# A change to a kernel

A Trainium2 kernel in raw Bass. Each change is traced through the code before it is run; then its result is given, and at the end why.

## The inputs

From the reference program:

~~~python
D_MODEL = 2048
BATCH = 1
SEQ = 256
DEPTH = 1
MEM_LEN = 256
MIX_W = D_MODEL
LRU_W = MIX_W // 4
LRU_BLOCKS = 4
LRU_CONV = 4
LRU_C = 8.0
ML_W = 3 * MIX_W // 8
ML_HEADS = 4
ML_DH = ML_W // ML_HEADS
ML_QKV_BLOCK = 4
ML_CONV = 4
ML_CHUNK = 128
MO_W = MIX_W - LRU_W - ML_W
MO_HEADS = 6
MO_DH = MO_W // MO_HEADS
MOBA_BLOCK = 256
MOBA_TOPK = 3
MOBA_Q_CHUNK = 16
XA_HEADS = 4
XA_DH = 128
XA_W = XA_HEADS * XA_DH
RMS_EPS = 1e-6
LN_EPS = 1e-5
NEG_INF = -1e30
SPLIT_SIZES = (LRU_W, LRU_W, ML_W, ML_W, ML_W, ML_HEADS, ML_HEADS, MO_W, MO_W, MO_W, MO_W)
IN_COLS = sum(SPLIT_SIZES)
SPLIT_POINTS = tuple(int(v) for v in np.cumsum(SPLIT_SIZES)[:-1])
DEPTH_2 = 2
GRID_W = 64
CTX_LEN = 256
N_MIXERS = 2
N_POOL_LAYERS = (DEPTH_2 + N_MIXERS - 1) // N_MIXERS
N_MLA_LAYERS = DEPTH_2 // N_MIXERS
POOL_WIDTH = D_MODEL
POOL_GROUPS = 4
POOL_GROUP_DIM = POOL_WIDTH // POOL_GROUPS
POOL_WINDOWS = (2, 4, 8, 16)
MLA_HEADS = 16
Q_LORA_RANK = 512
KV_LORA_RANK = 512
Q_BLOCK = 128
def setup_inputs(seed=0):
    out = dict(first_inputs(seed))
    for name, value in second_inputs(seed + 1).items():
        if name != "x":
            out[name + "_2"] = value
    return out
def setup_inputs(seed=0):
    import zlib
    import numpy as np
    out = dict(_drawn_inputs(seed))
    spreads = {}
    factors = {'mix_norm_g': 2.87,
     'lru_ba': 8.0,
     'lru_bx': 8.0,
     'ml_conv_b': 5.031,
     'ml_bi': 64.0,
     'ml_norm_g': 7.864,
     'xa_norm_g': 8.0,
     'mem_norm_g': 8.0,
     'ada_b_2': 3.274,
     'pool_b_grp_2': 8.0,
     'mla_q_norm_2': 3.429}
    for name, (base, spread) in spreads.items():
        noise = np.random.default_rng([zlib.crc32(name.encode()), seed]).standard_normal(out[name].shape)
        drawn = base * np.exp(spread * noise) if base else spread * noise
        out[name] = jnp.asarray(drawn.astype(out[name].dtype))
    for name, factor in factors.items():
        out[name] = (out[name] * factor).astype(out[name].dtype)
    return out
~~~

## The kernel

This version passes the check below. Parts that the changes do not touch are left out, as marked.

~~~python
from contextlib import ExitStack
import numpy as np
import concourse.bass as bass
from concourse import mybir
F32 = mybir.dt.float32
F32R = mybir.dt.float32r
ACT = mybir.ActivationFunctionType
ALU = mybir.AluOpType
AX = mybir.AxisListType
P = 128
T = 256
D = 2048
# ... lines 13 to 18 left out
class Product:
    def __init__(self, name, w, chunks, groups, tiles, seqs, kind, k_groups=1, stride=GW, width=None, pack=None,
                 half=0, src="xs", dest=None, col0=0, korder=None, banks=8, first=None):
# ... lines 22 to 24 left out
        self.tiles = tiles
# ... lines 26 to 30 left out
        self.half = half
# ... lines 32 to 40 left out
def plan(steps):
    chunk = tile = turn = 0
# ... lines 43 to 45 left out
    for p in steps:
# ... lines 47 to 51 left out
        p.bank, p.bank_wait = {}, {}
        if p.banks != banks:
            turn, banks = 0, p.banks
        if p.first is not None:
            turn = p.first
        for i in range(p.groups):
            for n in range(p.tiles):
# ... lines 59 to 65 left out
                bank = 2 * (i % 2) + n if p.kind == "token" else n if p.banks == 4 else RINGS[p.banks][turn % len(RINGS[p.banks])]
                turn += 1
# ... lines 68 to 78 left out
    place, at = {}, 0
# ... lines 80 to 87 left out
    of = {
        "mem_g": a["mem_norm_g"][0], "mix_g": a["mix_norm_g"][0], "c": a["c_2"][0], "c_ctx": a["c_ctx_2"],
        "lru_conv_w": a["lru_conv_w"][0], "xa_g": a["xa_norm_g"][0], "final_g": a["final_norm_g"],
        "pre0": a["pre_norm_2"][0], "ada_b0": a["ada_b_2"][0], "ada_b1": a["ada_b_2"][1], "pre1": a["pre_norm_2"][1],
        "post0": a["post_norm_2"][0], "post1": a["post_norm_2"][1], "pool_b": a["pool_b_grp_2"][0],
        "pool_s": a["pool_scale_2"][0], "ml_conv_w": a["ml_conv_w"][0], "ml_conv_b": a["ml_conv_b"][0],
# ... lines 94 to 118 left out
        assert self.order[key] == self.done, (key, self.order[key], self.done)
        ins.then_inc(self.sem, 1)
        if self.chain:
            self.chain.wait_ge(self.sem, self.done)
    def wait(self, eng, *key):
        eng.wait_ge(self.sem, self.order[key])
def build(nc, a, out):
    w_in, w_out = a["w_in"][0], a["w_out"][0]
    wq, wkv, wo = a["xa_wq"][0], a["xa_wkv"][0], a["xa_wo"][0]
    pw_in, pw_out = a["pool_w_in_2"][0], a["pool_w_out_2"][0]
    mw_in, mw_out, mw_uq, mw_ukv = a["mla_w_in_2"][0], a["mla_w_out_2"][0], a["mla_w_uq_2"][0], a["mla_w_ukv_2"][0]
    kv = Product("kv", wkv, 4, 2, 4, 1, "root1", half=1, dest=XAK, banks=5)
    win_a = Product("win_a", w_in, 4, 6, 4, 1, "root1", dest=LX)
    win_b = Product("win_b", w_in, 4, 1, 3, 1, "root1", dest=LX + 24, col0=6 * GW)
    win_c = Product("win_c", w_in, 4, 6, 4, 1, "root1", dest=MIXED, col0=3336, banks=4)
    mixa = Product("mixa", w_out, 2, 4, 4, 1, "add1", half=1, dest=0, korder=[0, 1], banks=2)
    mixo = Product("mixo", w_out, 2, 4, 4, 1, "add1", half=1, dest=0, korder=[2, 3], banks=2)
    xq = Product("xq", wq, 4, 1, 4, 1, "root1", dest=40, banks=5)
    xo = Product("xo", wo, 1, 4, 4, 1, "add1", src="ps", dest=0, banks=6)
    pu = [Product(f"pu{g}", pw_in, 4, 1, 4, 2, "copy2", dest=("pool_u", g), col0=g * GW, banks=6) for g in range(4)]
    pg = [Product(f"pg{g}", a["pool_w_grp_2"][0][g], 1, 1, 4, 2, "grp", src="ps", dest=("y", 4 * g), banks=6) for g in range(4)]
    pgate = [Product(f"pgate{g}", pw_in, 4, 1, 4, 2, "gate2", dest=("y", 4 * g), col0=D + g * GW, banks=6) for g in range(4)]
    po = Product("po", pw_out, 4, 4, 4, 2, "gain2", src="mixed", dest=("y", 0), korder=[3, 2, 1, 0], banks=6)
    ckv = Product("ckv", mw_in, 4, 1, 4, 2, "copy2", dest=("y", 4), col0=GW, banks=6)
    kr = Product("kr", mw_in, 4, 1, 1, 2, "copy2", dest=("kr", 0), col0=2 * GW, width=64, pack="twice", banks=6)
    cq = Product("cq", mw_in, 4, 1, 4, 1, "latent1", dest=[32, 34, 36, 38], korder=[3, 2, 1, 0], banks=6)
    GATES = [48 + 2 * k for k in range(8)] + [49 + 2 * k for k in range(8)]
    mg01 = Product("mg01", mw_in, 4, 2, 4, 1, "gate1", dest=GATES[0:8], col0=1088, korder=[3, 2, 1, 0], banks=6)
    mg2 = Product("mg2", mw_in, 4, 1, 4, 1, "gate1", dest=GATES[8:12], col0=1088 + 2 * GW, banks=6)
    mg3 = Product("mg3", mw_in, 4, 1, 4, 1, "gate1", dest=GATES[12:16], col0=1088 + 3 * GW, banks=6, first=2)
    Q_SETS = [[44, 45, 46], [71, 72, 73]]
    KV_SETS = [[32, 34, 36, 38], [40, 67, 42, 69]]
    uq = [Product(f"uq{j}", mw_uq, 1, 1, 3, 1, "copy1", half=1, width=384, pack="heads", col0=384 * j, dest=Q_SETS[j % 2], banks=4)
          for j in range(8)]
    ukv = [Product(f"ukv{j}", mw_ukv, 1, 1, 4, 2, "copy2", src="ps", col0=GW * j, dest=KV_SETS[j % 2], banks=4) for j in range(8)]
    mo = Product("mo", mw_out, 4, 4, 2, 1, "token", width=GW, banks=4)
    pool_chain = [pu[3], pu[2], pg[3], pu[1], pg[2], pu[0], pg[1], pgate[3], pg[0], pgate[2], pgate[1], pgate[0], po]
    products = [kv, win_a, win_b, win_c, mixa, mixo, xq, xo] + pool_chain + [cq, mg01, mg2, ckv, kr, mg3]
    for j in range(8):
        products += [uq[j], ukv[j]]
    products += [mo]
    plan(products)
    ada = {win_a: 1, po: 2}
    ada.update({p: 1 for p in pu})
    ada.update({p: 2 for p in pg + pgate + uq + ukv})
    SPARSE = {win_c: {divmod(c, 4): 2 for c in range(1, 24, 2)},
              mixa: {key: 2 for key in ((0, 0), (0, 1), (1, 1), (2, 0), (2, 1), (3, 1))},
              mixo: {(i, 1): 2 for i in range(4)},
              xq: {(0, 1): 2, (0, 3): 2}, xo: {(1, 0): 2, (3, 0): 2}}
    STRIP0, STRIP1, FIRST_ROWS = 24, 76, 64
    SPARSE[po] = {(i, j): 2 if (i, j) < (3, 2) else 0 for i in range(4) for j in range(4)}
    UNITS, unit = {}, 0
    for p in products:
        for key in [(p.name, i, j) for i in range(p.groups) for j in range(p.chunks)]:
            n = SPARSE[p].get(key[1:], 0) if p in SPARSE else ada.get(p, 0)
            UNITS[key] = list(range(unit, unit + n))
            unit += n
        if p is cq:
            assert unit == 160
    assert unit == 4 * 48
    ctx = ExitStack()
    with ctx:
        def sb(name, shape, dt=F32):
            return ctx.enter_context(nc.sbuf_tensor(name, shape, dt))
        def sem(name):
            return ctx.enter_context(nc.semaphore(name))
        all_steps = []
        def steps(name, order):
            st = Steps(sem(name), order)
            all_steps.append((name, st))
            return st
        BIG = sb("big", [P, NB, T])
        XS_AT = nc.sbuf_base
        XS = sb("operand", [P, KD, 2, 2 * T], F32R)
        PS_AT = nc.sbuf_base
        PS = sb("operand_small", [P, KC, 2, 2 * T], F32R)
        XSF = nc.alloc_sbuf_tensor_at("scratch", [P, KD, 2, 2 * T], F32, offset=XS_AT)
        PSF = nc.alloc_sbuf_tensor_at("scratch_small", [P, KC, 2, 2 * T], F32, offset=PS_AT)
        RAW = sb("raw", [P, 2, KC, GW])
        HI = sb("w_high", [P, 2, KC, GW], F32R)
        LO = sb("w_low", [P, 2, KC, GW], F32R)
        ARAW = sb("ada_raw", [P, 2, 2, GW])
        ACC = sb("ada_acc", [P, 2, GW])
        PICK = sb("row_picker", [P, 63])
        SUM4 = sb("strip_sum", [P, 24])
        PV = sb("vectors", [P, 3 * P])
        place = vector_places()
        V = {name: PV[:, place[name]:place[name] + n] for name, n in VECTORS}
        MODS = sb("modulations", [P, 6, KD])
        SC = sb("silu_c", [P, 2, KD])
        ident = sb("ident", [P, P])
        ones = sb("ones", [P, P])
        RST = sb("rstd", [P, T])
        small = sb("small", [P, 64])
        CQ_BIAS = sb("latent_query_bias", [P, 4])
        EPS = small[:, 60:61]
        EPSLN = small[:, 61:62]
        EPSSQ = small[:, 62:63]
        PB = [ctx.enter_context(nc.psum_tensor(f"bank{i}", [P, 512], F32)) for i in range(8)]
        raw_ready = [[sem(f"raw_ready{n}{h}") for h in range(2)] for n in range(2)]
        hi_ready, lo_ready, chunk_done, tile_done = sem("hi_ready"), sem("lo_ready"), sem("chunk_done"), sem("tile_done")
        dve_freed, act_freed = sem("bank_freed_dve"), sem("bank_freed_act")
        gate_ready, resid = sem("gate_ready"), sem("residual_step")
        ada_loaded = [sem("ada_loaded0"), sem("ada_loaded1")]
        ada_summed, rows_moved, rows_turned = sem("ada_summed"), sem("ada_rows_moved"), sem("ada_rows_turned")
        gate_rows_in = sem("gate_rows_in")
        ada_link = sem("ada_link")
        strips_done, strip_columns = sem("ada_strips_done"), sem("strip_columns")
        freed = {"dve": dve_freed, "act": act_freed}
        ident_in, blocks_in, mask_in, vec_in = [sem(n + "_in") for n in ("ident", "blockmask", "mlmask", "vectors")]
        mem_in, x_in, ctx_in = [[sem(f"{n}_in{q}") for q in range(4)] for n in ("mem", "x", "ctx")]
        ctx_rows_in = [sem(f"ctx_rows_in{h}") for h in range(2)]
        hf_ready, xh_ready, xs_ready = sem("normed"), sem("operand_high"), sem("operand_ready")
        out_done, md = sem("out_done"), sem("modulation_step")
        tile = lambda t: BIG[:, t, :]
        def spare(n):
            return XSF[:, n // 2, n % 2, T:2 * T]
        SMALL = PSF[:, :, :, :].rearrange("p k a t -> p (k a t)")
        blockmask, mlmask = spare(19)[:, 0:P], spare(19)[:, P:2 * P]
        block = ctx.enter_context(nc.Block())
        def sp_chunk(sp, p, i, j):
            c = p.chunk0 + p.chunks * i + j
            slot = c % 2
            cols = slice(p.col0 + p.stride * i, p.col0 + p.stride * i + p.width)
            for h in range(2):
                if c >= 2:
                    sp.wait_ge(lo_ready, 2 * (c - 2) + h + 1)
                row = (p.korder[j] * KC + 2 * h) * P
                src = p.w[row:row + 2 * P, cols].rearrange("(k p) n -> p k n", p=P)
                sp.dma_start(RAW[:, slot, 2 * h:2 * h + 2, 0:p.width], src).then_inc(raw_ready[slot][h], 16)
        def in_strips(u):
            return STRIP0 <= u < STRIP1
        def links(u):
            u -= max(0, min(u, STRIP1) - STRIP0)
            return 4 * u if u <= 160 - (STRIP1 - STRIP0) else 640 - 4 * (STRIP1 - STRIP0) + 2 * (u - 160 + STRIP1 - STRIP0)
        def sums_before(b):
            return min(b, -(-STRIP0 // 8)) + max(0, b - STRIP1 // 8)
        def sp_unit(sp, u):
            part, us = u % 8, u % 2
            if u >= 2 and in_strips(u - 2):
                sp.wait_ge(strips_done, (u - 2 - STRIP0) // 2 + 1)
            elif u >= 2:
                sp.wait_ge(ada_link, links(u - 1))
            layer, m = divmod(u // 8, 12)
            src = a["ada_w_2"][layer, 2 * part * P:2 * (part + 1) * P, GW * m:GW * (m + 1)]
            sp.dma_start(ARAW[:, us], src.rearrange("(k p) n -> p k n", p=P)).then_inc(ada_loaded[us], 16)
        def packed(p):
            if p.pack == "heads":
                def nope(buf, raw):
                    if raw:
                        return buf[:, :, 0:384].rearrange("p k (a n) -> p k a n", a=2)[:, :, :, 0:P]
                    return buf[:, :, 0:2 * P].rearrange("p k (a n) -> p k a n", a=2)
                def rope(buf, raw):
                    if raw:
                        return buf[:, :, 0:384].rearrange("p k (a n) -> p k a n", a=2)[:, :, :, P:P + 64]
                    return buf[:, :, 2 * P:3 * P].rearrange("p k (a n) -> p k a n", a=2)
                return [nope, rope]
            if p.pack == "twice":
                return [lambda buf, raw, r=r: buf[:, :, 0:64] if raw else buf[:, :, 64 * r:64 * r + 64] for r in range(2)]
            return [lambda buf, raw: buf[:, :, 0:p.width]]
        def act_high(act, p, i, j):
            c = p.chunk0 + p.chunks * i + j
            slot = c % 2
            for h in range(2):
                act.wait_ge(raw_ready[slot][h], 16 * (c // 2 + 1))
                if c >= 2:
                    act.wait_ge(chunk_done, 2 * (c - 2) + h + 1)
                ks = slice(2 * h, 2 * h + 2)
                for view in packed(p):
                    ins = nc.scalar.activation(view(HI[:, slot, ks, :], False), view(RAW[:, slot, ks, :], True), ACT.Copy)
                ins.then_inc(hi_ready, 1)
        def dve_low(dve, p, i, j):
            c = p.chunk0 + p.chunks * i + j
            slot = c % 2
            for h in range(2):
                dve.wait_ge(hi_ready, 2 * c + h + 1)
                ks = slice(2 * h, 2 * h + 2)
# ... lines 296 to 324 left out
        def act_evac(act, p, i, only=None):
            for n in range(p.tiles) if only is None else [only]:
                if p.kind == "copy1":
                    wait_tile(act, p, i, n)
                    nc.scalar.activation(dest_ap(p, i, n), PB[p.bank[i, n]][:, 0:T], ACT.Copy).then_inc(act_freed, 1)
                elif p.kind == "copy2":
# ... lines 331 to 338 left out
                    nc.scalar.activation(d, src, ACT.Copy).then_inc(act_freed, 1)
# ... lines 340 to 346 left out
                elif p.kind == "gain2":
# ... lines 348 to 351 left out
                    for q in range(2):
                        nc.scalar.activation(d[:, q * T:(q + 1) * T], bank[:, q * T:(q + 1) * T], ACT.Copy,
                                             scale=MODS[:, 4 + q, k:k + 1])
                    if k >= 3:
                        po_dve.wait(act, "s", k - 2)
                    nc.scalar.activation(ACC2 if k == 0 else SQ2[k % 2], bank[:, :], ACT.Square).then_inc(act_freed, 1)
                elif p.kind == "gate1":
                    wait_tile(act, p, i, n)
                    nc.scalar.activation(dest_ap(p, i, n), PB[p.bank[i, n]][:, 0:T], ACT.Sigmoid).then_inc(gate_ready, 1)
                elif p.kind == "gate2":
                    wait_tile(act, p, i, n)
                    if p is pgate[2]:
                        act.wait_ge(split_lo, splits["pp0"] + 4)
                    elif p is not pgate[3]:
                        act.wait_ge(resid, p.steps0 - 4 + n + 1)
                    nc.scalar.activation(GT(p, n), PB[p.bank[i, n]][:, :], ACT.Sigmoid).then_inc(gate_ready, 1)
        def dve_evac(dve, p, i, only=None):
            for n in range(p.tiles) if only is None else [only]:
                d = dest_ap(p, i, n)
                if p.kind == "sum1":
                    wait_tile(dve, p, i, n)
                    both = PB[p.bank[i, n]][:, :].rearrange("p (s t) -> p t s", s=2)
                    nc.vector.tensor_reduce(d, both, AX.X, ALU.add).then_inc(dve_freed, 1)
                if p.kind == "gate1":
                    dve.wait_ge(gate_ready, p.gate0 + p.tiles * i + n + 1)
                    nc.vector.tensor_tensor(d, d, PB[p.bank[i, n]][:, 0:T], ALU.mult).then_inc(dve_freed, 1)
                elif p.kind == "add1":
                    wait_tile(dve, p, i, n | 1 if p.banks == 2 else n)
                    nc.vector.tensor_tensor(d, own_half(p, PB[p.bank[i, n]], n), d, ALU.add).then_inc(dve_freed, 1)
                elif p.kind == "root1":
                    wait_tile(dve, p, i, n)
                    nc.vector.tensor_tensor(d, PB[p.bank[i, n]][:, 0:T], RM if p is kv else RST[:, :], ALU.mult).then_inc(dve_freed, 1)
                elif p.kind == "latent1":
                    wait_tile(dve, p, i, n)
                    bank = PB[p.bank[i, n]]
                    nc.vector.tensor_copy(CQ_BIAS[:, n:n + 1], bank[:, T:T + 1])
                    nc.vector.tensor_tensor(d, bank[:, 0:T], RX, ALU.mult).then_inc(dve_freed, 1)
                elif p.kind == "gate2":
                    dve.wait_ge(gate_ready, p.gate0 + n + 1)
                    nc.vector.tensor_tensor(GT(p, n), GT(p, n), PB[p.bank[i, n]][:, :], ALU.mult).then_inc(dve_freed, 1)
                    dve.wait_ge(dve_freed, p.free0 + n + 1)
                    nc.vector.tensor_tensor(d, GT(p, n), d, ALU.mult).then_inc(resid, 1)
        def dve_unit(dve, u):
            part, us = u % 8, u % 2
            dve.wait_ge(ada_loaded[us], 16 * (u // 2 + 1))
            if u == STRIP1:
                dve.wait_ge(strips_done, (STRIP1 - STRIP0) // 2)
            elif part == 0 and u >= 8:
                dve.wait_ge(ada_summed, sums_before(u // 8))
            sides = 2 if u < 160 else 1
            for k in range(2):
                for v in range(sides):
                    if (part == 0 or u == STRIP1) and k == 0:
                        ins = nc.vector.tensor_scalar(ACC[:, v], ARAW[:, us, k], SC[:, v, 2 * part:2 * part + 1], None, ALU.mult)
                    else:
                        dve.wait_ge(ada_link, links(u) + sides * k + v + 1 - sides)
                        ins = nc.vector.scalar_tensor_tensor(ACC[:, v], ARAW[:, us, k],
                                                             SC[:, v, 2 * part + k:2 * part + k + 1], ACC[:, v],
                                                             ALU.mult, ALU.add)
                    ins.then_inc(ada_link, 1)
        def dve_ada(dve, p, i, j):
            for u in UNITS[p.name, i, j]:
                if not in_strips(u):
                    dve_unit(dve, u)
        ZC = ACC[:, :, :].rearrange("p a t -> p (a t)")[:, 0:16 * 43].rearrange("p (k c) -> p k c", c=43)
        def dve_strip_columns(dve):
            dve.wait_ge(ada_summed, sums_before(STRIP0 // 8 + 1))
            dve.wait_ge(ident_in, 16)
            nc.vector.memset(ZC, 0.0).then_inc(strip_columns, 1)
            dve.wait_ge(strip_columns, 1)
            for v in range(2):
                nc.vector.tensor_copy(ZC[:, :, 11 + 12 * v:12 + 12 * v], SC[:, v, :].unsqueeze(2)).then_inc(strip_columns, 1)
            nc.vector.tensor_tensor(SUM4[:, :], ident[:, 0:24], ident[:, 32:56], ALU.add).then_inc(strip_columns, 1)
            for n in range(2):
                dve.wait_ge(strip_columns, 4 + n)
                nc.vector.tensor_tensor(SUM4[:, :], SUM4[:, :], ident[:, 64 + 32 * n:88 + 32 * n], ALU.add).then_inc(strip_columns, 1)
        def pe_strips(pe, u):
            if u == STRIP0:
                pe.wait_ge(strip_columns, 6)
            if u == FIRST_ROWS:
                pe.wait_ge(rows_moved, 1)
            for q in range(4):
                w, k = u + q // 2, q % 2
# ... lines 435 to 442 stand in the diff
            if b == STRIP1 // 8:
                pe.wait_ge(rows_moved, 1)
            if b == 12:
                pe.wait_ge(rows_moved, 2)
            m = b % 12
# ... lines 448 to 469 stand in the diff
        GATE_GAIN = [XSF[:, 12 + q, :, T:2 * T] for q in range(4)]
        gate_dve = steps("gate_rows_dve", [(x, q) for q in range(4) for x in ("b", "g")])
        def pool_gate_rows(pool):
            pool.wait_ge(chunk_done, 2 * (mg3.chunk0 + mg3.chunks))
            for q in range(4):
                bias = a["ada_b_2"][1:2, 2 * D + GW * q:2 * D + GW * (q + 1)]
                gain = a["post_norm_2"][1:2, GW * q:GW * (q + 1)]
                pool.dma_start(GATE_BIAS[q], halves(bias).to_broadcast([P, 2, T])).then_inc(gate_rows_in, 16)
                pool.dma_start(GATE_GAIN[q], halves(gain).to_broadcast([P, 2, T])).then_inc(gate_rows_in, 16)
        def dve_last_gates(dve, q):
            dve.wait_ge(ada_summed, sums_before(21 + q))
            if q == 0:
                dve.wait_ge(gate_rows_in, 16 * 8)
            gate_dve.inc(nc.vector.tensor_tensor(GATE[q], halves(PB[3][:, :]), GATE_BIAS[q], ALU.add), "b", q)
# ... lines 484 to 493 stand in the diff
            at = T * (n % 2) if p.banks == 2 else 0
            return bank[:, at:at + T]
        def pe_block(pe, p, i, j, n, k):
            slot = (p.chunk0 + p.chunks * i + j) % 2
            bank = PB[p.bank[i, n]]
            kk = p.korder[j] * KC + k
            hi, lo = HI[:, slot, k, n * P:(n + 1) * P], LO[:, slot, k, n * P:(n + 1) * P]
            first, last = j == 0 and k == 0, j == p.chunks - 1 and k == KC - 1
            if p.seqs == 1:
                x, out_ = (XS if p.src == "xs" else PS)[:, kk, :, p.half * T:(p.half + 1) * T], own_half(p, bank, n)
                first = first and not (p.banks == 2 and n % 2)
            elif p.src == "mixed":
                x, out_ = PS[:, kk - 12] if kk >= 12 else XS[:, kk], bank[:, :]
            else:
                x, out_ = (XS if p.src == "xs" else PS)[:, kk], bank[:, :]
            if p is cq:
                x, out_ = XS[:, kk, :, 0:T + 2], bank[:, 0:T + 2]
            if p.two_sums:
                pe.matmul(bank[:, :].rearrange("p (s t) -> p s t", s=2), hi, x, start=first, stop=False, skip_group_check=True)
            else:
                pe.matmul(out_, hi, x[:, 0, :], start=first, stop=False, skip_group_check=True)
                pe.matmul(out_, hi, x[:, 1, :], start=False, stop=False, skip_group_check=True)
            return pe.matmul(out_, lo, x[:, 0, :], start=False, stop=last, skip_group_check=True)
        def pe_bank(pe, p, i, n):
            if p.bank_wait[i, n]:
                pe.wait_ge(freed[p.bank_wait[i, n][0]], p.bank_wait[i, n][1])
        def pe_chunk(pe, p, i, j, slab=None):
            c = p.chunk0 + p.chunks * i + j
            for h in range(2):
                pe.wait_ge(lo_ready, 2 * c + h + 1)
                for n in range(p.tiles):
                    if j == 0 and h == 0:
                        pe_bank(pe, p, i, n)
                    for k in (2 * h, 2 * h + 1):
                        ins = pe_block(pe, p, i, j, n, k)
                    if n == p.tiles - 1:
                        ins.then_inc(chunk_done, 1)
                    elif h == 1 and j == p.chunks - 1:
                        ins.then_inc(tile_done, 1)
            if slab is not None:
                pe_modulation(pe, slab)
        def pe_modulation(pe, u):
            if in_strips(u):
                pe_strips(pe, u)
            else:
                pe_ada(pe, u // 8)
        def pe_half(pe, p, j, seq, tiles, last):
            c = p.chunk0 + j
            for h in range(2):
                pe.wait_ge(lo_ready, 2 * c + h + 1)
                for n in tiles:
                    if seq and h == 0 and j == 0:
                        pe_bank(pe, p, 0, n)
                    for k in (2 * h, 2 * h + 1):
                        slot, kk = c % 2, p.korder[j] * KC + k
                        hi, lo = HI[:, slot, k, n * P:(n + 1) * P], LO[:, slot, k, n * P:(n + 1) * P]
                        x, out_ = XS[:, kk, :, seq * T:(seq + 1) * T], PB[p.bank[0, n]][:, seq * T:(seq + 1) * T]
                        pe.matmul(out_, hi, x[:, 0, :], start=bool(seq) and k == 0 and j == 0, stop=False, skip_group_check=True)
                        pe.matmul(out_, hi, x[:, 1, :], start=False, stop=False, skip_group_check=True)
                        ins = pe.matmul(out_, lo, x[:, 0, :], start=False, stop=False, skip_group_check=True)
                if last and n == p.tiles - 1:
                    ins.then_inc(chunk_done, 1)
        def pe_tile(pe, p, n):
            if n == 0:
                pe.wait_ge(lo_ready, 2 * p.chunk0 + 1)
            pe_bank(pe, p, 0, n)
            for k in range(KC):
                if n == 0 and k == 2:
                    pe.wait_ge(lo_ready, 2 * p.chunk0 + 2)
                ins = pe_block(pe, p, 0, 0, n, k)
            if n == p.tiles - 1:
                ins.then_inc(chunk_done, 2)
            else:
                ins.then_inc(tile_done, 1)
        rs = gates = 0
        for p in products:
            if p.kind == "gate2":
                p.steps0, p.gate0 = rs, gates
                rs += p.tiles * p.groups
                gates += p.tiles
# ... lines 574 to 576 left out
        def slab_after(p, i, j):
            done = [u for u in UNITS[p.name, i, j] if (u % 2 == 0 if in_strips(u) else u % 8 == 7 or u == STRIP0 - 1)]
# ... lines 579 to 647 left out
        def act_norm_high(act, n, first=0, last=None):
            for k in range(first, n["nk"] if last is None else last):
                act.wait_ge(hf_ready, n["hf0"] + k + 1)
                if n["shift"] is None:
                    nc.scalar.activation(n["dst"](k, 0), hf_tile(n, k), ACT.Copy).then_inc(xh_ready, 1)
# ... lines 653 to 670 left out
        xs_dst = lambda half: (lambda k, part: XS[:, k, part, half * T:(half + 1) * T])
        ps_dst = lambda half: (lambda k, part: PS[:, k, part, half * T:(half + 1) * T])
# ... lines 673 to 688 left out
        RX, RY, RXC, RKV, RQ = tile(68), BIG[:, 76:78, :].rearrange("p a t -> p (a t)"), tile(76), \
            BIG[:, 20:22, :].rearrange("p a t -> p (a t)"), tile(22)
        own = {"pre0c": tile(76), "pre1": RX, "pre1c": RXC, "ckv": RKV[:, 0:T], "ckvc": RKV[:, T:2 * T], "cq": RQ}
        for name, n in norms.items():
            n["rst"] = own.get(name, RST[:, :])
        setup = steps("setup_dve", [("ones",), ("eps",), ("epsln",), ("epssq",), ("pick0",), ("pick1",), ("silu",)])
        sc_act = sem("silu_c_sigmoid")
        def dve_setup(dve):
# ... lines 697 to 700 left out
            setup.inc(nc.vector.memset(PICK[:, :], 0.0), "pick0")
            setup.wait(dve, "pick0")
            setup.inc(nc.vector.memset(PICK[:, 31:32], 1.0), "pick1")
# ... lines 704 to 711 left out
        operand_of = lambda half, q, part: XS[:, 4 * q:4 * q + 4, part, half * T:(half + 1) * T]
# ... lines 713 to 737 left out
        def act_front(act):
# ... lines 739 to 746 left out
            def channels_high(half, t0, gain, q, loaded, name):
                act.wait_ge(loaded[q], 16)
                for k in range(4):
                    ins = s(operand_of(half, q, 0)[:, k, :], tile(t0 + 4 * q + k), ACT.Copy,
# ... lines 751 to 793 left out
        def dve_front(dve):
# ... lines 795 to 797 left out
            def channels_low(half, t0, gain, q, high, name):
                front_act.wait(dve, high, q)
                for k in range(4):
                    ins = v.scalar_tensor_tensor(operand_of(half, q, 1)[:, k, :], tile(t0 + 4 * q + k),
                                                 V[gain][:, 4 * q + k:4 * q + k + 1],
                                                 operand_of(half, q, 0)[:, k, :].bitcast(F32), ALU.mult, ALU.subtract)
# ... lines 804 to 875 left out
        def stage_end(eng, me):
            stages[me] += 1
            eng.drain().then_inc(ends[me], 1)
            for other in ends:
                if other != me:
                    eng.wait_ge(ends[other], stages[me])
# ... lines 882 to 962 left out
        def pe_lru(pe, b):
            at = slice((b % 2) * T, (b % 2 + 1) * T)
# ... lines 965 to 967 left out
            lru_pe.inc(pe.matmul(PB[5][:, at], LW[:, b], xc(b), start=True, stop=True, skip_group_check=True), "r", b)
            lru_pe.inc(pe.matmul(PB[6][:, at], LW[:, 4 + b], xc(b), start=True, stop=True, skip_group_check=True), "i", b)
        def act_lru_gates(act, b):
            s, at = nc.scalar.activation, slice((b % 2) * T, (b % 2 + 1) * T)
# ... lines 972 to 994 left out
        def act_split(act, name, k, src, dst):
            nc.scalar.activation(dst, src, ACT.Copy).then_inc(split_hi, 1)
# ... lines 997 to 1067 left out
        def pe_mgates(pe):
# ... lines 1069 to 1075 left out
            for h in range(4):
                mg_pe.inc(pe.matmul(PB[5 + h // 2][:, (h % 2) * T:(h % 2 + 1) * T], SEL(h), rM,
                                    start=True, stop=True, skip_group_check=True), "M", h)
# ... lines 1079 to 1099 left out
        def act_projected(act, i):
            s = nc.scalar.activation
            mp_pe.wait(act, "q", i)
            mp_act.inc(s(QTT(i), PB[5][:, 0:T], ACT.Copy), "q", i)
            mp_pe.wait(act, "k", i)
            mp_act.inc(s(tile(KT + i), PB[6][:, 0:T], ACT.Copy, scale=DH ** -0.5), "k", i)
            mp_act.inc(s(KTV[:, i * P:(i + 1) * P], PB[6][:, T:T + P], ACT.Copy, scale=DH ** -0.5), "kt", i)
            mp_pe.wait(act, "v", i)
            mp_act.inc(s(VTV[:, :, i * P:(i + 1) * P], PB[7][:, 0:T].rearrange("p (c f) -> p c f", c=2), ACT.Copy), "v", i)
# ... lines 1109 to 1113 left out
        def act_gate_copy(act, i):
            og_pe.wait(act, "o", i | 1)
            og_so.inc(nc.scalar.activation(SOV[:, :, i * P:(i + 1) * P], gate_bank(i).rearrange("p (c f) -> p c f", c=2),
                                           ACT.Copy), "so", i)
# ... lines 1118 to 1137 left out
        def pe_project(pe, i):
# ... lines 1139 to 1145 left out
            pe.matmul(PB[6][:, 0:T], BD(3 * i + 1), UCT(i), start=True, stop=True, skip_group_check=True)
            st.inc(pe.matmul(PB[6][:, T:T + P], UCT(i)[:, 0:P], BD(3 * i + 1), start=True, stop=True,
                             skip_group_check=True), "k", i)
            for c in range(2):
                ins = pe.matmul(PB[7][:, c * P:(c + 1) * P], tile(U + i)[:, c * P:(c + 1) * P], BD(3 * i + 2),
                                start=True, stop=True, skip_group_check=True)
# ... lines 1152 to 1175 left out
        def pe_states(pe, h):
# ... lines 1177 to 1180 left out
            for n, (t, r0, r1, off) in enumerate(segs(h)):
                w = WK(h)[:, off:off + r1 - r0]
                pe.matmul(bank[r0:r1, 256 * n:256 * n + DH], w, VTV[:, 0, DH * h:DH * (h + 1)], start=True, stop=True,
                          skip_group_check=True)
                ins = pe.matmul(bank[r0:r1, 256 * n + DH:256 * n + 193], w, ones[:, 0:1], start=True, stop=True,
                                skip_group_check=True)
            mh_pe.inc(ins, "cs", h)
        def pe_scores(pe, u):
# ... lines 1189 to 1193 left out
            for n, (t, r0, r1, off) in enumerate(segs(h)):
                ins = pe.matmul(PB[6][:, (u % 2) * P:(u % 2 + 1) * P], BIG[r0:r1, KT + t, c * P:(c + 1) * P],
                                QTT(t)[r0:r1, c * P:(c + 1) * P], start=n == 0, stop=n == 1, skip_group_check=True)
            mh_pe.inc(ins, "s", u)
        def pe_values(pe, u):
# ... lines 1199 to 1209 left out
            pe.matmul(PB[5][:, at:at + DH], PT_(u), VTV[:, c, DH * h:DH * (h + 1)], start=True, stop=True, skip_group_check=True)
            mh_pe.inc(pe.matmul(PB[5][:, at + DH:at + 193], PT_(u), ones[:, 0:1], start=True, stop=True, skip_group_check=True),
                      "num", u)
        def act_states(act, h):
            mh_pe.wait(act, "cs", h)
            for n, (t, r0, r1, off) in enumerate(segs(h)):
                ins = nc.scalar.activation(CS[r0:r1, t, :], PB[CS_BANK[h]][r0:r1, 256 * n:256 * n + 193], ACT.Copy)
# ... lines 1217 to 1456 left out
        def pe_middle(pe):
            for c in range(24):
                i, j = divmod(c, 4)
# ... lines 1460 to 1462 left out
            for c in range(8):
                i, j = divmod(c, 2)
                pe_chunk(pe, mixa, i, j, slab_after(mixa, i, j))
                pe_moba(pe, c)
        def act_middle(act):
            for c in range(24):
                i, j = divmod(c, 4)
# ... lines 1470 to 1474 left out
            for c in range(8):
                act_high(act, mixa, *divmod(c, 2))
# ... lines 1477 to 1479 left out
        def dve_middle(dve):
            for c in range(24):
                i, j = divmod(c, 4)
# ... lines 1483 to 1490 left out
            for c in range(8):
                i, j = divmod(c, 2)
# ... lines 1493 to 1532 left out
        def act_cross_values(act, n):
            cr_pe.wait(act, "v", n)
            cr_act.inc(nc.scalar.activation(cr_two(n), PB[7][:, :], ACT.Copy), "v", n)
        def pe_cross(pe):
            def turn(h):
# ... lines 1538 to 1553 left out
            for h in range(HEADS):
                pe.wait_ge(dve_freed, xq.free0 + h + 1)
                for qt in range(2):
                    ins = pe.matmul(cr_scores(h)[:, qt * T:(qt + 1) * T], cr_q(h)[:, qt * P:(qt + 1) * P], cr_k(h),
                                    start=True, stop=True, skip_group_check=True)
                cr_pe.inc(ins, "s", h)
            cr_act.wait(pe, "v", 1)
            turn(0)
            for h in range(HEADS):
                if h + 1 < HEADS:
                    turn(h + 1)
                output(h)
        def act_cross(act):
# ... lines 1567 to 1575 left out
            def turned(h):
# ... lines 1577 to 1579 left out
                cr_act.inc(s(CP(h).rearrange("p a t -> p (a t)"), cr_turned(h)[:, :], ACT.Copy), "pt", h)
# ... lines 1581 to 1694 left out
        def act_moba(act, c):
            s = nc.scalar.activation
            def values(n):
                mb_pe.wait(act, "v", n)
                mb_act.inc(s(BIG[:, MV[2 * n]:MV[2 * n] + 2, :].rearrange("p a t -> p (a t)"), PB[(6, 7, 7)[n]][:, :], ACT.Copy),
# ... lines 1700 to 1707 left out
            def probs(h):
# ... lines 1709 to 1711 left out
                mb_act.inc(s(MP(h).rearrange("p a t -> p (a t)"), PB[6][:, :], ACT.Copy), "pt", h)
# ... lines 1713 to 1778 left out
        def dve_mods(dve, l, turn):
            v = nc.vector
            dve.wait_ge(rows_turned, turn + 1)
            four_cols = lambda ap: ap.rearrange("p (b n) -> p b n", n=4)
            for w in range(2):
                v.tensor_tensor(four_cols(MODS[:, 2 + w, :]), turned(turn)[:, w, 0:4, :], four_cols(V[f"ada_b{l}"][:, 0:16]), ALU.add).then_inc(md, 1)
                v.tensor_tensor(four_cols(MODS[:, w, :]), turned(turn)[:, w, 4:8, :], four_cols(V[f"ada_b{l}"][:, 16:32]), ALU.add).then_inc(md, 1)
# ... lines 1786 to 1796 left out
        def dve_gates(dve, l, turn):
            v = nc.vector
            dve.wait_ge(rows_turned, turn + 1)
            four_cols = lambda ap: ap.rearrange("p (b n) -> p b n", n=4)
            for w in range(2):
                v.tensor_tensor(four_cols(MODS[:, 4 + w, :]), turned(turn)[:, w, 8:12, :], four_cols(V[f"ada_b{l}"][:, 32:48]), ALU.add).then_inc(md, 1)
# ... lines 1803 to 1818 left out
        def pe_mixo(pe):
# ... lines 1820 to 1822 left out
            for c in range(8):
                i, j = divmod(c, 2)
# ... lines 1825 to 1829 left out
            for j in range(4):
                mix_dve.wait(pe, "l", 4 * j + 3)
                pe_chunk(pe, xq, 0, j, slab_after(xq, 0, j))
                if j == 0:
                    pe_rows(pe, 0)
                    ctx_dve.wait(pe, "d", 1)
                    ctx_pe.inc(pe.matmul(PB[6][:, T:2 * T], ones[:, :], DIAG_CTX, start=True, stop=True, skip_group_check=True),
# ... lines 1837 to 1841 left out
        def act_mixo(act):
            s = nc.scalar.activation
            def operand(i):
                for n in range(4):
                    k = 4 * i + n
                    act.wait_ge(dve_freed, mixo.free0 + k + 1)
                    mix_act.inc(s(XS[:, k, 0, 0:T], tile(k), ACT.Copy, scale=V["xa_g"][:, k:k + 1]), "h", k)
# ... lines 1849 to 1856 left out
            for c in range(8):
                i, j = divmod(c, 2)
# ... lines 1859 to 1884 left out
        def dve_mixo(dve):
# ... lines 1886 to 1894 left out
            for c in range(8):
                i, j = divmod(c, 2)
# ... lines 1897 to 2230 left out
        def pe_po_half(pe, j, h, seqs):
            c = po.chunk0 + 4 * 3 + j
            pe.wait_ge(lo_ready, 2 * c + h + 1)
            for n in range(4):
                for k in (2 * h, 2 * h + 1):
# ... lines 2236 to 2238 left out
                    for seq in seqs:
# ... lines 2240 to 2242 left out
                        for part in range(2):
                            pe.matmul(po_region(seq, n), hi, x[:, part, seq * T:(seq + 1) * T], start=first and part == 0,
                                      stop=False, skip_group_check=True)
                    for seq in seqs:
                        ins = pe.matmul(po_region(seq, n), lo, x[:, 0, seq * T:(seq + 1) * T], start=False,
                                        stop=j == 3 and k == 3, skip_group_check=True)
# ... lines 2249 to 2254 left out
        def act_po_latents(act):
            po_dve.wait(act, "s", 11)
            for n in range(4):
                k, d = 12 + n, dest_ap(po, 3, n)
                po_pe.wait(act, "x", n // 2)
                nc.scalar.activation(d[:, 0:T], po_region(0, n), ACT.Copy, scale=MODS[:, 4, k:k + 1])
                po_act.inc(nc.scalar.activation(tile(72 + n), po_region(0, n), ACT.Square), "x", n)
        def act_po_context(act, n):
            k, d = 12 + n, dest_ap(po, 3, n)
            wait_tile(act, po, 3, n | 1)
            nc.scalar.activation(d[:, T:2 * T], po_region(1, n), ACT.Copy, scale=MODS[:, 5, k:k + 1])
# ... lines 2266 to 2276 left out
        def act_shift_columns(act, k0, k1):
# ... lines 2278 to 2280 left out
            nc.scalar.activation(out_, shift, ACT.Copy).then_inc(shift_high, 1)
# ... lines 2282 to 2285 left out
        def act_raw_operand(act, g):
            post_dve.wait(act, "x", g)
            for k in range(4 * (3 - g), 4 * (3 - g) + 4):
                nc.scalar.activation(XS[:, k, 0, 0:T], tile(k), ACT.Copy, scale=MODS[:, 0, k:k + 1]).then_inc(raw_high, 1)
# ... lines 2290 to 2478 left out
        def pe_latents(pe):
            xs = lambda n, k: pe.wait_ge(xs_ready, norms[n]["xs0"] + k)
            def sums(bank, src, c0=0):
                for k in range(4):
                    ins = pe.matmul(PB[bank][:, c0:c0 + T], ones[:, :], BIG[:, src + k, :], start=k == 0, stop=k == 3,
                                    skip_group_check=True)
                return ins
            def square_sums(q):
                post_act.wait(pe, "x", q)
                for k in range(4):
                    ins = pe.matmul(PB[5][:, 0:T], ones[:, :], SQX[q % 2][:, k, :], start=q == 0 and k == 0,
                                    stop=q == 3 and k == 3, skip_group_check=True)
# ... lines 2491 to 2493 left out
            post_pe.inc(pe.matmul(PB[5][:, 0:T], ones[:, :], ACC2[:, 0:T], start=True, stop=True, skip_group_check=True), "ry")
# ... lines 2495 to 2506 left out
            for i in range(2):
                for j in range(4):
# ... lines 2509 to 2511 left out
                    if (i, j) == (0, 2):
                        po_dve.wait(pe, "sc", 3)
                        post_act.wait(pe, "rx")
                        post_pe.inc(pe.matmul(PB[5][:, T:2 * T], ones[:, :], ACC2[:, T:2 * T], start=True, stop=True,
                                              skip_group_check=True), "ryc")
# ... lines 2517 to 2528 left out
            pe.matmul(PB[5][:, 0:T], ones[:, :], tile(64), start=True, stop=True, skip_group_check=True)
            post_pe.inc(pe.matmul(PB[5][:, T:2 * T], ones[:, :], tile(68), start=True, stop=True, skip_group_check=True), "kv")
            post_pe.inc(pe.matmul(PB[4][:, 0:T], ones[:, :], tile(16), start=True, stop=True, skip_group_check=True), "cq")
# ... lines 2532 to 2573 left out
        before = lambda j, u, n: divmod(4 * j + u - n, 4)
# ... lines 2575 to 2659 left out
        def act_pairs(act):
# ... lines 2661 to 2669 left out
            def transposed(a, u):
# ... lines 2671 to 2674 left out
                la_act.inc(s(PPT[u % 2], PB[7][:, :], ACT.Copy), "pt", a, u)
            act_high(act, ukv[0], 0, 0)
            for j in range(10):
# ... lines 2678 to 2681 left out
                if j >= 2:
                    la_dve.wait(act, "o", j - 2, 3)
                    la_act.inc(s(XS[:, 2 * j - 4:2 * j - 2, 0, 0:T], OT, ACT.Copy), "hi", j - 2)
                if att:
                    for h in range(2):
# ... lines 2687 to 2689 left out
                        la_act.inc(s(VA[h].rearrange("p k d -> p (k d)"), PB[6 + h][:, :], ACT.Copy), "v", a, h)
# ... lines 2691 to 2816 left out
        piece = lambda n: (n // 2, n % 2, slice(GW * (n // 2), GW * (n // 2 + 1)))
# ... lines 2818 to 2825 left out
        def pe_tokens(pe, i, j):
            c = mo.chunk0 + 4 * i + j
            slot, end = c % 2, (i, j) == (3, 3)
            def part(h, n):
# ... lines 2830 to 2834 left out
                for k in (2 * h, 2 * h + 1):
                    x = XS[:, KC * j + k, :, n * P:(n + 1) * P]
                    pe.matmul(bank, x[:, 0, :], HI[:, slot, k, :], start=j == 0 and k == 0, stop=False, skip_group_check=True)
                    pe.matmul(bank, x[:, 0, :], LO[:, slot, k, :], start=False, stop=False, skip_group_check=True)
                    ins = pe.matmul(bank, x[:, 1, :], HI[:, slot, k, :], start=False, stop=j == 3 and k == 3,
                                    skip_group_check=True)
# ... lines 2841 to 2867 left out
        def act_mo(act):
            s = nc.scalar.activation
            for i in range(4):
                for j in range(4):
# ... lines 2872 to 2877 left out
                    if 6 <= c <= 13:
                        n = c - 6
                        xt_pe.wait(act, "t", n)
                        xt_act.inc(s(XT[:, n % 2, piece(n)[2]], PB[4 + n % 4][:, :], ACT.Copy), "c", n)
# ... lines 2882 to 2886 left out
        def dve_by_gates(dve, i, h):
            end_act.wait(dve, "q", i, h)
            cols = slice(GW * i, GW * (i + 1))
            nc.vector.tensor_tensor(halves(YT[:, h, cols]), halves(PB[mo.bank[i, h]][:, :]), GATE[i], ALU.mult).then_inc(dve_freed, 1)
        def dve_mo(dve):
# ... lines 2892 to 2899 left out
            for h in range(2):
# ... lines 2901 to 2906 left out
                for i in range(4):
                    cols = slice(GW * i, GW * (i + 1))
# ... lines 2909 to 2911 left out
        def pe_mo(pe):
            la_act.wait(pe, "hi", 7)
            la_dve.wait(pe, "lo", 7)
            for c in range(3, 16):
                pe_tokens(pe, *divmod(c, 4))
                if 4 <= c <= 11:
                    pe_turn_x(pe, c - 4)
        def sp_out(sp):
            for n in range(8):
                h, cols = n // 4, slice(GW * (n % 4), GW * (n % 4 + 1))
# ... lines 2922 to 2932 left out
        def _(sp):
# ... lines 2934 to 2938 left out
            for c in range(2, 16):
                sp_chunk(sp, mo, *divmod(c, 4))
# ... lines 2941 to 3013 left out
~~~

## The check

Each version is built for the chip and then run in the instruction-level simulator with its race detector on. The run must end, and the outputs must be finite and agree with the reference within bounds. A version can fail by a data race, a semaphore race, a deadlock, NaN or inf, wrong values, a read of memory that it has not written, or a refusal by the build. The simulator fills memory that was never written with NaN and refuses most reads of bytes that still belong to an earlier tile. The race detector takes semaphore waits and drains, with what follows from them, as order. Queue order serves between TensorE's matmuls and transposes, except in the row-tile case below; on another engine it does not order a compute instruction's write after an earlier compute instruction's read, whatever the distance. It also counts as data races, when nothing orders them, two engines on one PSUM bank and 32-partition quadrant, reads included; two matmuls from different row tiles of one tiling mode into one bank and quadrant; and two Pool instructions in which different Q7 cores both read or both write the same 16 partitions, the cores being counted from each operand's start partition. A wait on an engine's compute instruction covers its earlier compute instructions. Most reads of SBUF or PSUM bytes last written under another tensor's name are refused, padding included.

## Change 1, to the kernel above

~~~diff
--- before.py
+++ after.py
@@ -435,8 +435,15 @@
                 if k == 0:
                     pe.wait_ge(ada_loaded[w % 2], 16 * (w // 2 + 1))
                 m = w // 8
-                ins = pe.matmul(PB[4][32 * q:32 * q + 32, :], ZC[:, 2 * (w % 8) + k, 11 - m:43 - m], ARAW[:, w % 2, k, :],
-                                start=u == STRIP0 and q > 1, stop=False, skip_group_check=True)
+                z = ZC[:, 2 * (w % 8) + k, 11 - m:43 - m]
+                if u > STRIP0:
+                    ins = pe.matmul(PB[4][32 * q:32 * q + 32, :], z, ARAW[:, w % 2, k, :],
+                                    start=False, stop=False, skip_group_check=True)
+                else:
+                    for h in range(2):
+                        half = slice(T * h, T * h + T)
+                        ins = pe.matmul(PB[4][32 * q:32 * q + 32, half], z, ARAW[:, w % 2, k, half],
+                                        start=h != q // 2, stop=False, skip_group_check=True)
             ins.then_inc(strips_done, 1)
         def pe_ada(pe, b):
             pe.wait_ge(ada_link, links(8 * (b + 1)) if b != STRIP0 // 8 else links(STRIP0))
@@ -448,22 +455,27 @@
             if b >= 20:
                 ins = pe.matmul(PB[3][:, :], ones[:, :], ACC[:, 0, :], start=True, stop=True)
             else:
-                for v in range(2):
-                    r = 12 * v + m
-                    ins = pe.matmul(PB[4][32 * v:32 * v + 32, :], PICK[:, 31 - r:63 - r], ACC[:, v, :], start=b in (0, 12),
+                for g in range(4):
+                    h, v = divmod(g, 2)
+                    r, half = 12 * v + m, slice(T * h, T * h + T)
+                    ins = pe.matmul(PB[4][32 * g:32 * g + 32, half], PICK[:, 31 - r:63 - r], ACC[:, v, half], start=b in (0, 12),
                                     stop=b in (11, 19), skip_group_check=True)
             ins.then_inc(ada_summed, 1)
         ROWS = [BIG[:, t:t + 2, :].rearrange("p a t -> p (a t)") for t in (40, 74, 68)]
         TURN_BANK = {0: 6, 1: 5, 2: 4}
-        ROW_COUNT = {0: 128, 1: 128, 2: 64}
         def turned(turn):
             return PB[TURN_BANK[turn]][:, 0:96].rearrange("p (n v m) -> p v m n", n=4, v=2)
         def act_rows(act, turn):
             if turn == 0:
                 act.wait_ge(strips_done, (FIRST_ROWS - STRIP0) // 2)
             act.wait_ge(ada_summed, sums_before((STRIP0 // 8 + 1, 12, 20)[turn]))
-            rows_ = ROW_COUNT[turn]
-            nc.scalar.activation(ROWS[turn][0:rows_, :], PB[4][0:rows_, :], ACT.Copy).then_inc(rows_moved, 1)
+            if turn < 2:
+                ins = nc.scalar.activation(ROWS[turn], PB[4][:, :], ACT.Copy)
+            else:
+                for h in range(2):
+                    own = (slice(64 * h, 64 * h + 64), slice(T * h, T * h + T))
+                    ins = nc.scalar.activation(ROWS[turn][own], PB[4][own], ACT.Copy)
+            ins.then_inc(rows_moved, 1)
         halves = lambda ap: ap.rearrange("p (s t) -> p s t", s=2)
         GATE = [XSF[:, 4 + q, :, T:2 * T] for q in range(4)]
         GATE_BIAS = [XSF[:, 8 + q, :, T:2 * T] for q in range(4)]
@@ -484,10 +496,9 @@
             gate_dve.inc(nc.vector.tensor_tensor(GATE[q], GATE[q], GATE_GAIN[q], ALU.mult), "g", q)
         def pe_rows(pe, turn):
             pe.wait_ge(rows_moved, turn + 1)
-            rows_ = ROW_COUNT[turn]
-            pick = SUM4[0:rows_, :]
             for n in range(4):
-                ins = pe.matmul(PB[TURN_BANK[turn]][:, 24 * n:24 * n + 24], ROWS[turn][0:rows_, n * P:(n + 1) * P], pick,
+                rows_ = slice(0, P) if turn < 2 else slice(64 * (n // 2), 64 * (n // 2) + 64)
+                ins = pe.matmul(PB[TURN_BANK[turn]][:, 24 * n:24 * n + 24], ROWS[turn][rows_, n * P:(n + 1) * P], SUM4[rows_, :],
                                 start=True, stop=True, skip_group_check=True)
             ins.then_inc(rows_turned, 1)
         def own_half(p, bank, n):
~~~

### Trace

1. Hunks in order.
 - `pe_strips`: at `u == STRIP0` each strip matmul is cut into two 256-column halves of PB[4], with `start=h != q // 2`. Later units keep full width with `start=False`. Semaphore `strips_done`.
 - `pe_ada`, b < 20: two 512-column matmuls become four 256-column ones. Quadrant g takes half h = g//2 of vector v = g%2. Semaphore `ada_summed`.
 - `act_rows`: `ROW_COUNT` is dropped. Turns 0 and 1 copy the whole bank; turn 2 copies partitions 0-63 by columns 0-255 and partitions 64-127 by columns 256-511. Semaphore `rows_moved`.
 - `pe_rows`: in turn 2, n = 0, 1 contract partitions 0-63 and n = 2, 3 contract partitions 64-127 of ROWS and SUM4. Output in PB[TURN_BANK[turn]], semaphore `rows_turned`.

2. `pe_ada` layout by hand. At b=0, m=0:
 - g=0 writes partitions 0-31, columns 0-255, v=0, r=0.
 - g=1 writes partitions 32-63, columns 0-255, v=1, r=12.
 - g=2 writes partitions 64-95, columns 256-511, v=0.
 - g=3 writes partitions 96-127, columns 256-511, v=1.

 All carry `start=True`, each in its own quadrant, so no start hits another's bits. b=1 and b=2 add to the same halves. PICK is read over 128 partitions in a 32-column window, and ACC's slice is 256 columns; both are legal. All four are column tiles with K=128, which the rule on row tiles does not concern. The increment sits on the last, and matmuls complete in program order. This layout is sound up to b=2.

3. `pe_strips` at u=24, m=3. Does a start in one half leave the other half alone? The Trainium skill (PSUM) states that a first matmul clears the written-bits over the whole 2 KiB bank in the quadrants it writes, not only over its own columns.
 - q=0: h=0 has `start = 0 != 0 = False` and adds to columns 0-255. h=1 has start True: it writes columns 256-511 and clears the bits of columns 0-255 too.
 - q=1 is the same.
 - q=2: h=0 has `start = 0 != 1 = True` and clears all bits of partitions 64-95. h=1, start False, finds its bits clear and overwrites columns 256-511, losing the b=0..2 sums there.
 - q=3 is the same.

4. Middle trip, u=26: every matmul is full width with start False. In quadrants 0 and 1 the bits of columns 0-255 are still clear, so the sums of b=0..2 and the u=24 part are overwritten. Columns 256-511 add. So rows m=0, 1, 2 vanish in both halves: ZC's window contributes zeros to rows other than its own m. The passing code relies on this same bank-wide clear in `first = first and not (p.banks == 2 and n % 2)`, where the odd tile's half gets no start of its own. The result is finite but wrong: the shift columns `MODS[:, 2 + w, :]` lose three of their four blocks' products. It surfaces when the outputs are compared.

5. Ordering around turns 0 and 1. `act_rows(0)` waits `strips_done` at (64-24)/2 = 20, the pair u=62. `pe_strips` at u=64 waits `rows_moved` 1. For turn 1, ACT waits `ada_summed` at `sums_before(12)` and `pe_ada` at b=12 waits `rows_moved` 2. The new writes into quadrants 2 and 3 at b=9..11 stand behind the first wait and before the second copy. Every column of all four quadrants has been written by the strips, so the full copy reads no unwritten bytes. These close.

6. `act_rows(2)`: after b=12..19 the useful data are exactly partitions 0-63 by columns 0-255 and 64-127 by columns 256-511. `start=b in (0, 12)` leaves the stale data of the other halves, but `own` skips them. Two ACT copies write disjoint blocks of ROWS[2] (BIG tiles 68, 69). The increment is on the second; a wait on it covers the first. The start partition 64 comes from dim 0. No bank conflict: PE writes PB[4] again only in `pe_rows(2)`, which waits `rows_moved` 3.

7. `pe_rows(2)`, coverage:
 - n=0: stationary ROWS[2][0:64, 0:128], moving SUM4[0:64, :], output PB[4][:, 0:24].
 - n=1: ROWS[2][0:64, 128:256], output columns 24-47.
 - n=2: ROWS[2][64:128, 256:384], moving SUM4[64:128, :], output columns 48-71.
 - n=3: ROWS[2][64:128, 384:512], output columns 72-95.

 Everything read was copied in step 6. SUM4 adds identity blocks at 0, 32, 64 and 96, so partitions 64-87 and 96-119 hold the needed picks. Each output is a single start/stop matmul, so clearing neighbours' bits does not lose data.

8. `pe_rows(2)`, hazard: do n=1 and n=2 come from different row tiles? Both contract 64 partitions and write all 128 output partitions, so both have the same array shape. The start partition is 0 for n=0, 1 and 64 for n=2, 3, and the tensor engine page ties the row tile to the operands' start partition. All four write PB[4], since `TURN_BANK` gives 4 for turn 2, over all four quadrants. There is no wait between loop trips; only the last `ins` increments `rows_turned`.

9. The Trainium skill (PSUM) says two TensorE writes from different row tiles of one tiling mode into one bank and quadrant collide, and that software must synchronise them. Disjoint columns do not help, because the guard is bank by quadrant. The check names this pair as a data race and excepts it from queue order. Before the change, turn 2 used partitions 0-63 for all four n, one row tile. `pe_scores` is no counterexample: its `segs` lines are left out, but a head of 192 rows in two pieces over 128-partition tiles needs pieces of 128 and 64, so its two matmuls differ in mode.

10. Weighing. Two faults are certain on every schedule: lost modulation sums (steps 3 and 4), finite and noticed only at the output comparison, and the row-tile conflict in PB[4] (steps 8 and 9), noticed by the race detector when turn 2 runs. No printed line gives NaN, a hang or a build refusal. The race is met before the outputs are compared, so the forecast is a data race, with wrong values as the result if the detector let it through.

Verdict before the run: it fails with a data race (chance of passing: 2 in 100).

### Result

The version failed with a data race.

~~~text
PsumBankConflict: PSUM bank conflict (core 0): PE WRITE(bank4) and the earlier PE WRITE(bank4) both use PSUM bank 4, partitions 0-31, and nothing orders them: the earlier instruction is PE instruction #7071 and engine PE is only synchronized with PE instructions through #7045. PSUM collision: two Tensor Engine matmuls from different row tiles (stationary operands at SBUF partitions 0 and 64, tiling mode 64x128) write the same PSUM bank quadrant (partitions 0-127 and 0-127) without ordering. The PE array runs different row tiles of one tiling mode concurrently; on trn2 this is NRT error 1004 (PSUM_COLLISION) at 4 or more fp32 columns per matmul and silently wrong sums at 1-2 columns.
Prior Instruction I-16657 :  PE Matmult out=[dt.float32@bank4_set+24:[[512, 128], [1, 24]]] in=[dt.float32@strip_sum_set:[[24, 64], [1, 24]], dt.float32@big_set+17536:[[19968, 64], [1, 128]]] start_tensor_calc=True stop_tensor_calc=True tile_size=(64, 128) tile_position=(0, 0) 
Current Instruction I-16658 :  PE Matmult out=[dt.float32@bank4_set+48:[[512, 128], [1, 24]]] in=[dt.float32@strip_sum_set+1536:[[24, 64], [1, 24]], dt.float32@big_set+1295616:[[19968, 64], [1, 128]]] start_tensor_calc=True stop_tensor_calc=True tile_size=(64, 128) tile_position=(64, 0) 
~~~

## Trying a fix

Steps 8 and 9 found it: I-16657 (`n == 1`, bank4+24, row 0) and I-16658 (`n == 2`, bank4+48, row 64) are unordered 64x128 row tiles. A repair can be a completion wait between them. Steps 3 and 4 require `start=False` on both strip halves.

~~~diff
--- before.py
+++ after.py
@@ -444,5 +444,5 @@
                         half = slice(T * h, T * h + T)
                         ins = pe.matmul(PB[4][32 * q:32 * q + 32, half], z, ARAW[:, w % 2, k, half],
-                                        start=h != q // 2, stop=False, skip_group_check=True)
+                                        start=False, stop=False, skip_group_check=True)
             ins.then_inc(strips_done, 1)
         def pe_ada(pe, b):
@@ -498,4 +498,7 @@
             pe.wait_ge(rows_moved, turn + 1)
             for n in range(4):
+                if (turn, n) == (2, 2):
+                    ins.then_inc(strips_done, 1)
+                    pe.wait_ge(strips_done, (STRIP1 - STRIP0) // 2 + 1)
                 rows_ = slice(0, P) if turn < 2 else slice(64 * (n // 2), 64 * (n // 2) + 64)
                 ins = pe.matmul(PB[TURN_BANK[turn]][:, 24 * n:24 * n + 24], ROWS[turn][rows_, n * P:(n + 1) * P], SUM4[rows_, :],
~~~

The strips raise `strips_done` to 26, so the increment on `n == 1` makes 27, and the wait puts `n == 2` behind both row-0 matmuls. Printed waits need at most 26. At `u == STRIP0` the untouched halves still have the clear bits left by b=0, so `start=False` overwrites there and adds in the halves holding sums. The remaining risk is a left-out use of `strips_done` or of tile 69's upper partitions; passing is likely. Chance of passing: 90 in 100.

The patched version passed the check.

The run confirms that the version passes with both edits. The added wait orders exactly the two row tiles of turn 2, so it cures the conflict and gives up only their overlap. `start=False` was not run alone, so its need rests on the written-bits rule. With it, the `for h in range(2)` split in `pe_strips` does what one full-width matmul would. The patched version was not run on a chip.

## Why change 1 failed

The deciding rule comes from the Trainium skill (PSUM): matmuls from different row tiles of one tiling mode may not write one bank and quadrant unordered, even at disjoint columns. Before the change, turn 2 contracted partitions 0-63 for every n, so a single row tile wrote the bank.

A chip would be harmed: at 24 columns per matmul, both the skill and the message give error 1004.

The trace in hindsight. Steps 8 and 9 decided it.

Step 6 is false in "PE writes PB[4] again only in `pe_rows(2)`": `pe_latents` also writes `PB[4][:, 0:T]` for "cq". Its order against turn 2 is not printed.

Step 9's remark on `pe_scores` rests on the left-out `segs`.

The second fault, in steps 3 and 4, follows from the bank-wide clear, but no run showed it. The patched version lacks it: the strips use `start=False` throughout.

To carry over. When a change splits a contraction by partitions, check whether matmuls from different row tiles of one tiling mode write one PSUM bank and quadrant with no completion wait between them. When it splits by columns, check which written-bits each start clears across the bank.
